# A change to a kernel

A Trainium2 kernel in raw Bass. Each change is traced through the code before it is run; then its result is given, and at the end why.

## The inputs

From the reference program:

~~~python
D_MODEL = 1024
BATCH = 1
SEQ = 512
DEPTH = 2
CONV_WIDTH = D_MODEL
CONV_K = 3
HEAD_DIM = 64
V_HEAD_DIM = 2 * HEAD_DIM
N_DIFF_HEADS = D_MODEL // V_HEAD_DIM
QK_WIDTH = N_DIFF_HEADS * 2 * HEAD_DIM
ATTN_WIDTH = N_DIFF_HEADS * V_HEAD_DIM
ROT_DIM = HEAD_DIM // 4
ROPE_THETA = 500000.0
Q_BLOCK = 128
D_FF = ((8 * D_MODEL // 3 + 255) // 256) * 256
NORM_EPS = 1e-6
N_BRANCHES = 2
IN_WIDTH = 3 * CONV_WIDTH + 2 * QK_WIDTH + ATTN_WIDTH + N_BRANCHES * D_MODEL
kernel_name = "hybrid_gated_conv_diffattn_macaron_encoder"
_drawn_inputs = setup_inputs
def setup_inputs(seed: int = 0) -> dict:
    key = jax.random.key(seed)
    ks = jax.random.split(key, 14)
    nrm = jax.random.normal
    D = D_MODEL
    return {
        "x": nrm(ks[0], (BATCH, SEQ, D), jnp.float32),
        "w_in": nrm(ks[1], (DEPTH, D, IN_WIDTH), jnp.float32) * D ** -0.5,
        "b_gate": nrm(ks[2], (DEPTH, N_BRANCHES * D), jnp.float32) * 0.01,
        "conv_w": nrm(ks[3], (DEPTH, CONV_K, CONV_WIDTH), jnp.float32) * CONV_K ** -0.5,
        "w_conv_out": nrm(ks[4], (DEPTH, CONV_WIDTH, D), jnp.float32) * CONV_WIDTH ** -0.5,
        "w_attn_out": nrm(ks[5], (DEPTH, ATTN_WIDTH, D), jnp.float32) * ATTN_WIDTH ** -0.5,
        "lam_vec": nrm(ks[6], (DEPTH, 4, HEAD_DIM), jnp.float32) * 0.1,
        "subln_w": 1.0 + 0.02 * nrm(ks[7], (DEPTH, V_HEAD_DIM), jnp.float32),
        "w_o": nrm(ks[8], (DEPTH, D, D), jnp.float32) * D ** -0.5,
        "ffn1_w13": nrm(ks[9], (DEPTH, D, 2 * D_FF), jnp.float32) * D ** -0.5,
        "ffn1_w2": nrm(ks[10], (DEPTH, D_FF, D), jnp.float32) * D_FF ** -0.5,
        "ffn2_w13": nrm(ks[11], (DEPTH, D, 2 * D_FF), jnp.float32) * D ** -0.5,
        "ffn2_w2": nrm(ks[12], (DEPTH, D_FF, D), jnp.float32) * D_FF ** -0.5,
        "norm_w": 1.0 + 0.02 * nrm(ks[13], (DEPTH, 6, D), jnp.float32),
    }
def setup_inputs(seed=0):
    import zlib
    import numpy as np
    out = dict(_drawn_inputs(seed))
    spreads = {}
    factors = {'b_gate': 8.0, 'subln_w': 3.994}
    for name, (base, spread) in spreads.items():
        noise = np.random.default_rng([zlib.crc32(name.encode()), seed]).standard_normal(out[name].shape)
        drawn = base * np.exp(spread * noise) if base else spread * noise
        out[name] = __import__('jax').numpy.asarray(drawn.astype(out[name].dtype))
    for name, factor in factors.items():
        out[name] = (out[name] * factor).astype(out[name].dtype)
    return out
~~~

## The kernel

This version passes the check below. Parts that the changes do not touch are left out, as marked.

~~~python
import math
import numpy as np
import concourse.bass as bass
from concourse import mybir
from contextlib import ExitStack
DEPTH = 2
D = 1024
T = 512
DFF = 2816
HEADS = 8
P = 128
KT = D // P
FT = DFF // P
UP = FT // 2
TT = T // P
# ... lines 16 to 18 left out
STAGE = 2048
FFN = 2 * UP + UP
PAIRS = HEADS // 2
ATT = 6
MIX = ATT * PAIRS + 4 * 4 + 4
STAGES = 2 * FFN + MIX
M0 = FFN
GC0 = M0 + ATT * PAIRS
CO0 = GC0 + 4
AO0 = CO0 + 4
GA0 = AO0 + 4
WO0 = GA0 + 4
F20 = M0 + MIX
# ... lines 32 to 37 stand in the diff
    f32, f32r, i32 = mybir.dt.float32, mybir.dt.float32r, mybir.dt.int32
    ALU, ACT, AX = mybir.AluOpType, mybir.ActivationFunctionType, mybir.AxisListType
    ds = bass.ds
    with ExitStack() as ctx:
        def sb(name, shape, dt=f32):
            return ctx.enter_context(nc.sbuf_tensor(name, shape, dt))
        def sem(name):
            return ctx.enter_context(nc.semaphore(name))
# ... lines 46 to 48 left out
        yw = sb("yw", [P, KT, T])
        hid = sb("hid", [P, FT, T])
        raw = sb("raw", [P, 2, STAGE])
        wh = sb("wh", [P, 2, STAGE], f32r)
        wl = sb("wl", [P, 2, STAGE], f32r)
# ... lines 54 to 59 left out
        vh = sb("vh", [P, TT, 2, P], f32r)
        vl = sb("vl", [P, TT, 2, P], f32r)
        cosT = sb("cosT", [P, T])
        sinT = sb("sinT", [P, T])
# ... lines 64 to 70 stand in the diff
        bg = sb("bg", [P, DEPTH, 2, KT])
        cw = sb("cw", [P, DEPTH, 3, KT])
        sub = sb("sub", [P, DEPTH])
        lamc = sb("lamc", [P, 2, DEPTH])
        nlam = sb("nlam", [P, DEPTH])
        lsum = sb("lsum", [P, 2 * DEPTH])
        lexp = sb("lexp", [P, 2 * DEPTH])
        rv = sb("rv", [P, TT])
        rt = sb("rt", [P, TT])
        ry = sb("ry", [P, TT])
# ... lines 81 to 84 left out
        rtall = sb("rtall", [P, TT])
        gz, th, uz = yw[:, 0:2, :], yw[:, 2:4, :], yw[:, 4:6, :]
        zq, zk, shuf = yw[:, 0:2, :], yw[:, 2:4, :], yw[:, 4:6, :]
        pm = yw[:, 6:8, :]
        convb = hid[:, 18:20, :]
        att = hid[:, 16:18, :]
        cu = hid[:, 20:22, :]
        gatez = hid[:, 16:18, :]
        gateth = hid[:, 18:20, :]
# ... lines 94 to 107 stand in the diff
        y_scaled, co_read, ao_read = sem("y_scaled"), sem("co_read"), sem("ao_read")
        z_ready, q_hi, qk_lo = sem("z_ready"), sem("q_hi"), sem("qk_lo")
        v_hi, v_lo = sem("v_hi"), sem("v_lo")
# ... lines 111 to 117 stand in the diff
        N_CONST = 10
# ... lines 119 to 126 stand in the diff
                    .then_inc(w_loaded[slot], 16)
            def wide_src(w, L, col):
                return w[L, :, ds(col, 256)].rearrange("(k p) c -> p k c", p=P)
            def deep_src(w, L, row):
                return w[L, ds(row, 2 * P), :].rearrange("(k p) c -> p k c", p=P)
            def ffn(L, s0, w13, w2):
                a = s0 % 2
                with sp.Fori(0, UP) as i:
                    load(L, s0 + i * 2, a, wide_src(w13, L, i * 256))
                    load(L, s0 + i * 2 + 1, 1 - a, wide_src(w13, L, i * 256 + DFF))
                s1 = s0 + 2 * UP
                with sp.Fori(0, UP // 2) as i:
# ... lines 139 to 141 left out
            def four(L, s0, src):
                for n in range(4):
                    load(L, s0 + n, (s0 + n) % 2, src(n))
            with sp.Fori(0, DEPTH) as L:
                ffn(L, 0, ffn1_w13, ffn1_w2)
                with sp.Fori(0, PAIRS) as i:
                    for n, first in enumerate((3 * D, 4 * D, 5 * D, 0, D, 2 * D)):
                        load(L, M0 + i * ATT + n, (M0 + n) % 2, wide_src(w_in, L, i * 256 + first))
                four(L, GC0, lambda n: wide_src(w_in, L, 6 * D + n * 256))
                four(L, CO0, lambda n: deep_src(w_conv_out, L, n * 2 * P))
                four(L, AO0, lambda n: deep_src(w_attn_out, L, n * 2 * P))
                four(L, GA0, lambda n: wide_src(w_in, L, 7 * D + n * 256))
# ... lines 154 to 160 stand in the diff
        def _(pool):
# ... lines 162 to 184 stand in the diff
                    act.wait_ge(w_used, L * STAGES + s - 1)
                for q, v in ready:
                    act.wait_ge(q, v)
# ... lines 188 to 210 stand in the diff
                a = s0 % 2
                G = (L * 2 + w) * UP
                pre(L, n)
                def step(i, s, last, first=False):
# ... lines 215 to 217 left out
                    if first:
# ... lines 219 to 222 left out
                step(0, s0, False, first=True)
                with act.Fori(1, UP - 1) as i:
                    step(i, s0 + i * 2, False)
                step(UP - 1, s0 + 2 * (UP - 1), True)
                s1 = s0 + 2 * UP
                with act.Fori(0, (UP - 3) // 2) as i:
# ... lines 229 to 239 stand in the diff
                split(L, 0, 0, first=True)
                split(L, 1, 1, first=True)
                ffn(L, 0, 0, 0)
                split(L, M0, 1)
                post(L, 0)
                split(L, M0 + 1, 0)
                pre(L, 1)
                def qk(A, hh):
                    act.wait_ge(z_ready, A * 2 + 2)
                    if hh:
                        act.wait_ge(s_ready, A * 8 + 4)
                    act.activation(qh[:, :], zq[:, hh, :], ACT.Copy)
                    act.activation(kh[0:HD, 0, :], zk[0:HD, hh, :], ACT.Copy)
                    act.activation(kh[HD:P, 1, :], zk[HD:P, hh, :], ACT.Copy).then_inc(q_hi, 1)
                def softmax(A, j):
                    act.wait_ge(s_max, A * 8 + j + 1)
                    for c in range(2):
                        act.activation(pm[:, c, :], PS[:, SC + c, :], ACT.Exp, bias=nmx[:, j % 2, c:c + 1], scale=SCALE,
                                       accum_out=psums[:, j % 2, c:c + 1]).then_inc(s_exp, 1)
                def a_evac(A, j):
                    act.wait_ge(a_tr, A * 8 + j + 1)
                    if j % 4 == 0:
                        act.wait_ge(pv, A * 2 + j // 4 + CREDIT)
                    act.activation(aT[:, 0, :, (j % 4) * P:(j % 4 + 1) * P],
                                   PS[:, TR, :].rearrange("p (k q) -> p k q", q=P), ACT.Copy).then_inc(a_hi, 1)
                def v_split(i, s):
                    act.wait_ge(w_used, L * STAGES + s + 1)
                    for t in range(TT):
                        ins = act.activation(vh[:, t, :, :], PS[:, t // 2, (t % 2) * 256:(t % 2 + 1) * 256]
                                             .rearrange("p (h d) -> p h d", d=P), ACT.Copy, scale=rtall[:, t:t + 1])
                    ins.then_inc(v_hi, 1)
                def o_evac(A, i, hh):
                    act.wait_ge(pv, A * 2 + hh + 1 + CREDIT)
                    act.activation(sq[:, 1, :], PS[:, OB, :], ACT.Square)
                    act.activation(hid[:, ds(i * 2 + 8 + hh, 1), :], PS[:, OB, :].unsqueeze(1), ACT.Copy).then_inc(o_sq, 1)
# ... lines 275 to 314 left out
                def gate(n, g, t, dst):
                    act.wait_ge(gate_z, L * 8 + 4 * g + t + 1)
                    for j in range(2):
                        ins = act.activation(dst[:, j, :], gatez[:, j, :], ACT.Tanh, scale=0.5,
                                             bias=bg[:, ds(L, 1), g, 2 * t + j])
                    ins.then_inc(gate_th, 1)
# ... lines 321 to 326 left out
                for t in range(4):
                    if t < 2:
                        split(L, CO0 + t + 2, (CO0 + t) % 2, hid[:, 2 * t + 4:2 * t + 6, :], [(conv_done, L * PAIRS + t + 3)])
                    else:
                        split(L, CO0 + t + 2, (CO0 + t) % 2, hid[:, 2 * t + 4:2 * t + 6, :], [(o_done, L * HEADS + 2 * t - 2 + CREDIT)])
                for t in range(2):
                    split(L, AO0 + t + 2, (AO0 + t) % 2, hid[:, 2 * t + 12:2 * t + 14, :], [(o_done, L * HEADS + 2 * t + 6 + CREDIT)])
                split(L, AO0 + 4, AO0 % 2)
                for m in range(KT):
                    act.wait_ge(y_ready, L * (5 * KT) + 2 * KT + m + 1)
                    act.activation(hid[:, 8 + m, :], PS[:, m, :], ACT.Copy, scale=0.5).then_inc(ao_read, 1)
# ... lines 338 to 344 left out
                for t in range(3):
                    if t < 2:
                        split(L, WO0 + t + 2, (WO0 + t) % 2, hid[:, 2 * t + 4:2 * t + 6, :], [(m_ready, L * 4 + t + 3)])
                    else:
                        split(L, F20, F20 % 2)
                post(L, 1)
                split(L, F20 + 1, (F20 + 1) % 2)
                ffn(L, 1, F20, 2)
# ... lines 353 to 361 stand in the diff
                pe.matmul(PS[:, bank, :], hi, xlo, start=False, stop=False)
                return pe.matmul(PS[:, bank, :], lo, xhi, start=False, stop=stop)
            def wide_ops(L, s, slot, ordinal, banks, norm=None):
                def step(k, j):
                    def run():
                        if k == 0 and j == 0:
                            pe.wait_ge(w_lo, L * STAGES + s + (RAW_CREDIT + 1))
                            pe.wait_ge(wide_read, L * WIDE + ordinal + (READ_CREDIT - 1))
                        if norm is not None and j == 0:
                            pe.wait_ge(xw_ready, L * (3 * KT) + norm * KT + k + 1)
                        mm = product(banks + j, slot, k * 256 + j * P, xh[:, k, :], xl[:, k, :], k == 0, k == KT - 1)
                        if k == KT - 1 and j == 1:
                            mm.then_inc(w_used, 1)
                    return run
                return [step(k, j) for k in range(KT) for j in range(2)]
            def wide_stage(*a, **kw):
# ... lines 378 to 395 stand in the diff
                    ops.pop(0)()
                    ops.pop(0)()
                for k in range(KT):
                    go(a)
# ... lines 400 to 407 left out
            def deep_stage(L, s, slot, first, last, bank_free=None, y=None):
                pe.wait_ge(w_lo, L * STAGES + s + (RAW_CREDIT + 1))
                for m in (list(range(KT)) if last or bank_free is None else [4, 5, 6, 7, 0, 1, 2, 3]):
                    if bank_free is not None:
                        bank_free(m)
                    for kk in range(2):
                        mm = product(m, slot, kk * D + m * P, jit[:, slot, 0, kk, :], jit[:, slot, 1, kk, :],
                                     first and kk == 0, last and kk == 1)
                    if last:
                        mm.then_inc(y_ready, 1)
                if last:
                    pe.drain()
                    pe.sem_inc(w_used, 1)
                else:
                    mm.then_inc(w_used, 1)
# ... lines 423 to 440 left out
            with pe.Fori(0, DEPTH) as L:
# ... lines 442 to 445 left out
                def v_ops(L, s, slot, ordinal):
                    def step(t, k0):
                        def run():
                            if t == 0 and k0 == 0:
                                pe.wait_ge(w_lo, L * STAGES + s + (RAW_CREDIT + 1))
                                pe.wait_ge(wide_read, L * WIDE + ordinal + (READ_CREDIT - 1))
                            o = PS[:, t // 2, (t % 2) * 256:(t % 2 + 1) * 256]
                            for k in (k0, k0 + 1):
# ... lines 454 to 456 left out
                                mm = pe.matmul(o, xl[:, k, t * P:(t + 1) * P], hi, start=False, stop=(k == KT - 1))
                            if t == TT - 1 and k0 == KT - 2:
                                mm.then_inc(w_used, 1)
                        return run
                    return [step(t, k0) for t in range(TT) for k0 in range(0, KT, 2)]
                def stage_ops(i, n):
                    s, slot, o = M0 + i * ATT + n, (M0 + n) % 2, o0 + i * ATT + n
# ... lines 464 to 467 left out
                def scores(A, j):
                    hh, qt = j // 4, j % 4
                    if qt == 0:
                        pe.wait_ge(qk_lo, A * 2 + hh + 1)
                    pe.wait_ge(s_exp, A * 16 + 2 * j + CREDIT)
                    q = slice(qt * P, (qt + 1) * P)
                    for c in range(2):
                        pe.matmul(PS[:, SC + c, :], qh[:, q], kh[:, c, :], start=True, stop=False)
                        pe.matmul(PS[:, SC + c, :], qh[:, q], kl[:, c, :], start=False, stop=False)
                        mm = pe.matmul(PS[:, SC + c, :], ql[:, q], kh[:, c, :], start=False, stop=True)
                    mm.then_inc(s_ready, 1)
                def a_transpose(A, j):
                    pe.wait_ge(a_ready, A * 8 + j + 1)
                    pe.wait_ge(a_lo, A * 8 + j + CREDIT)
                    for kt in range(TT):
                        mm = pe.transpose(PS[:, TR, kt * P:(kt + 1) * P], att[:, j % 2, kt * P:(kt + 1) * P], ident[:, :])
                    mm.then_inc(a_tr, 1)
                def values(A, hh):
                    pe.wait_ge(a_lo, A * 8 + 4 * hh + 4 + CREDIT)
                    pe.wait_ge(v_lo, A + 1)
                    pe.wait_ge(o_done, A * 2 + hh + CREDIT)
                    for kt in range(TT):
                        pe.matmul(PS[:, OB, :], vh[:, kt, hh, :], aT[:, 0, kt, :], start=(kt == 0), stop=False)
                        pe.matmul(PS[:, OB, :], vh[:, kt, hh, :], aT[:, 1, kt, :], start=False, stop=False)
                        mm = pe.matmul(PS[:, OB, :], vl[:, kt, hh, :], aT[:, 0, kt, :], start=False, stop=(kt == TT - 1))
                    mm.then_inc(pv, 1)
                def out_stat(A, hh):
                    pe.wait_ge(o_sq, A * 2 + hh + 1)
                    for t in range(TT):
# ... lines 497 to 504 stand in the diff
                    for j in range(8):
                        scores(A, j)
                        work(flow, 6)
                        if j == 5:
# ... lines 509 to 515 left out
                def tail(i, flow):
                    A = L * PAIRS + i
# ... lines 518 to 533 left out
                for t in range(4):
                    def gates_read(m):
                        if m == 0:
                            pe.wait_ge(wide_read, L * WIDE + o1 + 4 + READ_CREDIT)
                        if m == 4:
                            pe.wait_ge(o_done, L * HEADS + HEADS + CREDIT)
# ... lines 540 to 553 left out
                norm_wide(L, 3)
                ffn(L, F20, o1 + 8, 2)
        @block.vector
        def _(dve):
# ... lines 558 to 569 stand in the diff
            dve.tensor_tensor(sub[:, :], sub[:, :], lamc[:, 1, :], ALU.mult)
            lv = lamv.rearrange("p (l a b d) -> p (l a) b d", l=DEPTH, a=2, b=2)
            prod = hid[:, 1, 0:DEPTH * 2 * HD].rearrange("p (l d) -> p l d", d=HD)
            dve.tensor_tensor(prod, lv[:, :, 0, :], lv[:, :, 1, :], ALU.mult)
            dve.drain()
            dve.tensor_reduce(lsum[:, :], prod, AX.X, ALU.add).then_inc(lam_sum, 1)
            dve.wait_ge(lam_exp, 1)
            le = lexp[:, :].rearrange("p (l a) -> p l a", a=2)
            dve.tensor_tensor(nlam[:, :], le[:, :, 1], le[:, :, 0], ALU.subtract)
            dve.drain()
            dve.tensor_tensor(nlam[:, :], nlam[:, :], lamc[:, 0, :], ALU.subtract).then_inc(params, 1)
            dve.drain()
            def rsqrt(bank_cols, count, done):
                dve.tensor_scalar(rv[:, :], bank_cols, 1.0 / count, EPS, ALU.mult, ALU.add)
                dve.drain()
# ... lines 585 to 602 stand in the diff
                dve.tensor_tensor(wl[:, slot, :], raw[:, slot, :], wh[:, slot, :].bitcast(f32), ALU.subtract).then_inc(w_lo, 1)
            def x_lo(L, n, k):
# ... lines 605 to 628 stand in the diff
                dve.tensor_tensor(dst, PS[:, bank:bank + 2, :], rows(rpre[:, :]), ALU.mult).then_inc(done, 1)
            def used(L, s):
                dve.wait_ge(w_used, L * STAGES + s + 1)
# ... lines 632 to 639 stand in the diff
                    scaled(gz, 0, wide_read)
                    dve.drain()
                    dve.sem_inc(gz_ready, 1)
                    if not first:
# ... lines 644 to 648 left out
                    dve.scalar_tensor_tensor(out=gz, in0=th, scalar=1.0, in1=gz, op0=ALU.add, op1=ALU.mult)
                    dve.drain()
                    dve.scalar_tensor_tensor(out=hid[:, ds(i * 2, 2), :], in0=gz, scalar=0.5, in1=uz,
                                             op0=ALU.mult, op1=ALU.mult).then_inc(h_ready, 1)
                    dve.drain()
                step(0, s0, False, first=True)
                with dve.Fori(1, UP - 1) as i:
                    step(i, s0 + i * 2, False)
                step(UP - 1, s0 + 2 * (UP - 1), True)
                s1 = s0 + 2 * UP
                with dve.Fori(0, (UP - 3) // 2) as i:
                    split(L, s1 + i * 2 + 2, a, hid[:, ds(i * 4 + 4, 2), :])
# ... lines 661 to 676 stand in the diff
                    dve.tensor_tensor(shuf, shuf, rows(sinT[:, :]), ALU.mult)
                    dve.tensor_tensor(z, z, rows(cosT[:, :]), ALU.mult)
                    dve.drain()
                    dve.tensor_tensor(z, z, shuf, ALU.add).then_inc(z_ready, 1)
                    dve.drain()
                def qk(A, hh):
                    dve.wait_ge(q_hi, A * 2 + hh + 1)
                    dve.tensor_tensor(ql[:, :], zq[:, hh, :], qh[:, :].bitcast(f32), ALU.subtract)
                    dve.tensor_tensor(kl[0:HD, 0, :], zk[0:HD, hh, :], kh[0:HD, 0, :].bitcast(f32), ALU.subtract)
                    dve.tensor_tensor(kl[HD:P, 1, :], zk[HD:P, hh, :], kh[HD:P, 1, :].bitcast(f32), ALU.subtract) \
                       .then_inc(qk_lo, 1)
                def row_max(A, j):
                    dve.wait_ge(s_ready, A * 8 + j + 1)
                    dve.tensor_reduce(mx[:, :], PS[:, SC:SC + 2, :], AX.X, ALU.max)
                    dve.drain()
                    dve.tensor_scalar(nmx[:, j % 2, :], mx[:, :], -SCALE, None, ALU.mult).then_inc(s_max, 1)
                def combine(A, j):
                    dve.wait_ge(s_exp, A * 16 + 2 * j + 2 + CREDIT)
                    dve.reciprocal(rsum[:, :], psums[:, j % 2, :])
                    dve.drain()
                    if j >= 2:
                        dve.wait_ge(a_tr, A * 8 + j - 1)
                    dve.tensor_scalar(att[:, j % 2, :], pm[:, 1, :], rsum[:, 1:2], nlam[:, ds(L, 1)], ALU.mult, ALU.mult)
                    dve.drain()
                    dve.scalar_tensor_tensor(out=att[:, j % 2, :], in0=pm[:, 0, :], scalar=rsum[:, 0:1], in1=att[:, j % 2, :],
                                             op0=ALU.mult, op1=ALU.add).then_inc(a_ready, 1)
                def a_evac(A, j):
                    dve.wait_ge(a_hi, A * 8 + j + 1)
                    sl = slice((j % 4) * P, (j % 4 + 1) * P)
                    dve.tensor_tensor(aT[:, 1, :, sl], PS[:, TR, :].rearrange("p (k q) -> p k q", q=P),
                                      aT[:, 0, :, sl].bitcast(f32), ALU.subtract).then_inc(a_lo, 1)
                def v_split(A):
                    dve.wait_ge(v_hi, A + 1)
                    for t in range(TT):
                        ins = dve.scalar_tensor_tensor(
                            out=vl[:, t, :, :], in0=PS[:, t // 2, (t % 2) * 256:(t % 2 + 1) * 256].rearrange("p (h d) -> p h d", d=P),
                            scalar=rtall[:, t:t + 1], in1=vh[:, t, :, :].bitcast(f32), op0=ALU.mult, op1=ALU.subtract)
# ... lines 714 to 720 stand in the diff
                    dve.scalar_tensor_tensor(out=o, in0=o, scalar=sub[:, ds(L, 1)], in1=PS[:, OB, :].unsqueeze(1),
                                             op0=ALU.mult, op1=ALU.mult).then_inc(o_done, 1)
                def conv(i):
                    yc2 = hid[:, ds(i * 2, 2), :]
                    dve.tensor_tensor(cu, cu, yc2, ALU.mult)
                    dve.drain()
                    for n in (1, 0, 2):
                        for hh in range(2):
                            w3 = cw[:, ds(L, 1), n, ds(i * 2 + hh, 1)]
                            u = cu[:, hh:hh + 1, :]
                            yc = hid[:, ds(i * 2 + hh, 1), :]
                            if n == 1:
                                dve.tensor_scalar(yc, u, w3, None, ALU.mult)
                                continue
                            to, of = (slice(1, T), slice(0, T - 1)) if n == 0 else (slice(0, T - 1), slice(1, T))
                            dve.scalar_tensor_tensor(out=yc[:, :, to], in0=u[:, :, of], scalar=w3, in1=yc[:, :, to],
                                                     op0=ALU.mult, op1=ALU.add)
                        dve.drain()
                    dve.tensor_tensor(yc2, yc2, convb, ALU.mult).then_inc(conv_done, 1)
                    dve.drain()
                def qkv(i, first=False):
# ... lines 742 to 758 stand in the diff
                    combine(A, 0)
                    row_max(A, 1)
                    combine(A, 1)
# ... lines 762 to 767 left out
                    qk(A, 1)
                    used(L, s)
                    scaled(convb, 2, wide_read)
# ... lines 771 to 777 stand in the diff
                    row_max(A, 6)
                    a_evac(A, 4)
                    combine(A, 6)
                    used(L, s + 1)
                    scaled(hid[:, ds(i * 2, 2), :], 0, wide_read)
                    out_norm(A, 0)
                    row_max(A, 7)
# ... lines 785 to 801 stand in the diff
                    attend(i)
                    qkv(i + 1)
                attend(PAIRS - 1)
                for t in range(4):
                    used(L, GC0 + t)
                    dve.wait_ge(gate_th, L * 8 + t + CREDIT)
                    scaled(gatez, 2 * (t % 2), wide_read)
# ... lines 809 to 815 stand in the diff
                    split(L, CO0 + t + 2, (CO0 + t) % 2, hid[:, 2 * t + 4:2 * t + 6, :])
                dve.wait_ge(gate_th, L * 8 + 4 + CREDIT)
                for m in range(KT):
                    dve.wait_ge(y_ready, L * (5 * KT) + KT + m + 1)
                    dve.scalar_tensor_tensor(out=hid[:, m, :], in0=yw[:, m, :], scalar=1.0, in1=PS[:, m, :],
                                             op0=ALU.add, op1=ALU.mult).then_inc(co_read, 1)
# ... lines 822 to 828 left out
                for t in range(4):
                    used(L, GA0 + t)
                    scaled(gatez, 2 * (t % 2), wide_read)
                    dve.drain()
                    dve.sem_inc(gate_z, 1)
# ... lines 834 to 837 left out
                    dve.wait_ge(gate_th, L * 8 + 5 + t + CREDIT)
                    dve.scalar_tensor_tensor(out=gateth, in0=gateth, scalar=1.0, in1=hid[:, 8 + 2 * t:10 + 2 * t, :],
                                             op0=ALU.add, op1=ALU.mult)
                    dve.drain()
                    dve.scalar_tensor_tensor(out=hid[:, 2 * t:2 * t + 2, :], in0=hid[:, 2 * t:2 * t + 2, :], scalar=0.5,
                                             in1=gateth, op0=ALU.mult, op1=ALU.add).then_inc(m_ready, 1)
                    dve.drain()
                for t in range(3):
                    if t < 2:
# ... lines 847 to 855 stand in the diff
    inv = (np.float32(500000.0) ** (-np.arange(0, rot, 2, dtype=np.float32) / np.float32(rot))).astype(np.float32)
    ang = np.arange(T, dtype=np.float32)[None, :] * inv[:, None]
    cos, sin = np.cos(ang).astype(np.float32), np.sin(ang).astype(np.float32)
    C, S = np.ones((P, T), np.float32), np.zeros((P, T), np.float32)
# ... lines 860 to 863 left out
def kernel(**inputs):
# ... lines 865 to 868 left out
    init = [0.8 - 0.6 * math.exp(-0.3 * l) for l in range(DEPTH)]
    lam_const = np.broadcast_to(np.array(init + [1.0 - v for v in init], np.float32), (P, 2 * DEPTH))
    def columns(v):
        return v.reshape(-1, P).T
    arrays = {
        "xT": a["x"][0].T, "w_in": a["w_in"], "w_conv_out": a["w_conv_out"], "w_attn_out": a["w_attn_out"],
        "w_o": a["w_o"], "ffn1_w13": a["ffn1_w13"], "ffn1_w2": a["ffn1_w2"], "ffn2_w13": a["ffn2_w13"],
        "ffn2_w2": a["ffn2_w2"], "norm_wT": columns(a["norm_w"]), "b_gateT": columns(a["b_gate"]),
        "conv_wT": columns(a["conv_w"]), "sublnT": columns(a["subln_w"]), "lam_vec": a["lam_vec"],
# ... lines 878 to 886 left out
~~~

## The check

Each version is built for the chip and then run in the instruction-level simulator with its race detector on. The run must end, and the outputs must be finite and agree with the reference within bounds. A version can fail by a data race, a semaphore race, a deadlock, NaN or inf, wrong values, a read of memory that it has not written, or a refusal by the build. The simulator fills memory that was never written with NaN and refuses most reads of bytes that still belong to an earlier tile.

## Change 1, to the kernel above

~~~diff
--- before.py
+++ after.py
@@ -32,6 +32,8 @@
 WIDE = 2 * 2 * UP + ATT * PAIRS + 8
 RAW_CREDIT = 2
 READ_CREDIT = 2
+LAST_ORDER = (0, 1, 3, 2, 5, 7, 4, 6)
+POOL_SUMS = 5
 CREDIT = 1
 def encoder_kernel(nc, xT, w_in, w_conv_out, w_attn_out, w_o, ffn1_w13, ffn1_w2, ffn2_w13, ffn2_w2,
                    norm_wT, b_gateT, conv_wT, sublnT, lam_vec, ropeC, ropeS, ident_in, lam_const, out):
@@ -64,7 +66,6 @@
         rpre = sb("rpre", [P, T])
         acc = sb("acc", [P, T])
         sq = sb("sq", [P, 2, T])
-        diag = sq[:, 0, :].rearrange("p (t c) -> p t c", c=P)
         ones = sb("ones", [P, P])
         ident = sb("ident", [P, P])
         nw = sb("nw", [P, DEPTH, 6, KT])
@@ -94,14 +95,17 @@
         lamv = hid[:, 0, 0:DEPTH * 4 * HD]
         PS = ctx.enter_context(nc.psum_tensor("PS", [P, 8, T], f32))
         SC, TR, OB = 4, 6, 7
-        consts_in, x_in, y_out = sem("consts_in"), sem("x_in"), sem("y_out")
+        small_in, tables_in, y_out = sem("small_in"), sem("tables_in"), sem("y_out")
+        x_in = [sem(f"x_in{k}") for k in range(KT)]
         cleared, params = sem("cleared"), sem("params")
         lam_sum, lam_exp = sem("lam_sum"), sem("lam_exp")
         w_loaded = [sem("w_loaded0"), sem("w_loaded1")]
         w_hi, w_lo, w_used = sem("w_hi"), sem("w_lo"), sem("w_used")
-        x_ready, x_hi, xw_ready = sem("x_ready"), sem("x_hi"), sem("xw_ready")
-        sq_ready, acc_done = sem("sq_ready"), sem("acc_done")
-        stat, diag_ready, wide, r_ready = sem("stat"), sem("diag_ready"), sem("wide"), sem("r_ready")
+        u_ready = sem("u_ready")
+        x_new = [sem("x_even"), sem("x_odd")]
+        x_hi, xw_ready = sem("x_hi"), sem("xw_ready")
+        sq_ready, acc_done, acc_ready = sem("sq_ready"), sem("acc_done"), sem("acc_ready")
+        stat, rt_ready, wide, r_ready = sem("stat"), sem("rt_ready"), sem("wide"), sem("r_ready")
         wide_read = sem("wide_read")
         gz_ready, th_ready, h_ready = sem("gz_ready"), sem("th_ready"), sem("h_ready")
         y_ready = sem("y_ready")
@@ -111,7 +115,7 @@
         s_ready, s_max, s_exp = sem("s_ready"), sem("s_max"), sem("s_exp")
         a_ready = sem("a_ready")
         a_tr, a_hi, a_lo = sem("a_tr"), sem("a_hi"), sem("a_lo")
-        pv, o_sq, o_stat, o_diag, o_wide, o_done = (sem("pv"), sem("o_sq"), sem("o_stat"), sem("o_diag"),
+        pv, o_sq, o_stat, o_rt, o_wide, o_done = (sem("pv"), sem("o_sq"), sem("o_stat"), sem("o_rt"),
                                                     sem("o_wide"), sem("o_done"))
         conv_done = sem("conv_done")
         gate_z, gate_th, m_ready = sem("gate_z"), sem("gate_th"), sem("m_ready")
@@ -119,8 +123,6 @@
         block = ctx.enter_context(nc.Block())
         @block.sync
         def _(sp):
-            for k in range(KT):
-                sp.dma_start(x[:, k, :], xT[k * P:(k + 1) * P, :]).then_inc(x_in, 16)
             def load(L, s, slot, src):
                 sp.wait_ge(w_lo, L * STAGES + s + (RAW_CREDIT - 1))
                 sp.dma_start(raw[:, slot, :].rearrange("p (k c) -> p k c", c=src.shape[-1]), src) \
@@ -154,7 +156,7 @@
                 four(L, WO0, lambda n: deep_src(w_o, L, n * 2 * P))
                 ffn(L, F20, ffn2_w13, ffn2_w2)
             for k in range(KT):
-                sp.wait_ge(x_ready, DEPTH * 3 * KT - KT + k + 1 + CREDIT)
+                sp.wait_ge(x_new[k % 2], DEPTH * (3 * KT // 2) + k // 2 + 1)
                 sp.dma_start(out[k * P:(k + 1) * P, :], x[:, k, :]).then_inc(y_out, 16)
             sp.wait_ge(y_out, 16 * KT)
         @block.gpsimd
@@ -162,23 +164,56 @@
             pool.memset(ones[:, :], 1.0).then_inc(cleared, 1)
             for t in (kh, kl):
                 pool.memset(t[:, :, :].bitcast(f32), 0.0).then_inc(cleared, 1)
-            def sums(L, n):
-                for k in range(1, KT - 1):
-                    pool.wait_ge(sq_ready, L * (6 * KT) + n * KT + k + 1)
-                    if k > 1:
-                        pool.wait_ge(acc_done, L * 36 + n * 6 + k - 1)
-                    pool.tensor_tensor(acc[:, :], acc[:, :], sq[:, k % 2, :], ALU.add).then_inc(acc_done, 1)
+            def split(L, s, slot, after=False):
+                if after:
+                    pool.wait_ge(w_lo, L * STAGES + s + RAW_CREDIT)
+                pool.wait_ge(w_hi, L * STAGES + s + 1)
+                pool.tensor_tensor(wl[:, slot, :], raw[:, slot, :], wh[:, slot, :].bitcast(f32), ALU.subtract) \
+                    .then_inc(w_lo, 1)
+            def update(L, n, k, order=range(KT)):
+                pool.wait_ge(u_ready, L * (3 * KT) + n * KT + order.index(k) + 1)
+                pool.wait_ge(x_in[k], 16)
+                pool.tensor_tensor(x[:, k, :], x[:, k, :], yw[:, k, :], ALU.add).then_inc(x_new[1], 1)
+            def add(L, n, k, src):
+                pool.wait_ge(sq_ready, L * (6 * KT) + n * KT + k + 1)
+                if k > 1:
+                    pool.wait_ge(acc_done, L * (6 * POOL_SUMS) + n * POOL_SUMS + k - 1)
+                pool.tensor_tensor(acc[:, :], acc[:, :], src, ALU.add).then_inc(acc_done, 1)
+            def pre(L, n):
+                for step in (1, 3, -1, 5, -2, -3, 7, -4, -5):
+                    if step > 0:
+                        update(L, n, step)
+                    else:
+                        add(L, 2 * n, -step, yw[:, -step, :])
+            def post(L, n):
+                for k in range(1, POOL_SUMS + 1):
+                    add(L, 2 * n + 1, k, sq[:, k % 2, :])
             with pool.Fori(0, DEPTH) as L:
-                with pool.Fori(0, 6) as n:
-                    sums(L, n)
+                split(L, 0, 0, after=True)
+                pre(L, 0)
+                post(L, 0)
+                split(L, M0 + 1, (M0 + 1) % 2, after=True)
+                pre(L, 1)
+                with pool.Fori(0, ATT * PAIRS // 2) as i:
+                    split(L, M0 + 2 + i * 2, M0 % 2)
+                    split(L, M0 + 3 + i * 2, (M0 + 1) % 2)
+                post(L, 1)
+                split(L, F20 + 1, (F20 + 1) % 2, after=True)
+                pre(L, 2)
+                post(L, 2)
+            for k in range(1, KT, 2):
+                update(DEPTH, 0, k, LAST_ORDER)
         @block.scalar
         def _(act):
-            for dst, src in ((nw, norm_wT), (bg, b_gateT), (cw, conv_wT), (sub, sublnT), (lamc, lam_const),
-                             (cosT, ropeC), (sinT, ropeS), (ident, ident_in)):
+            for dst, src in ((nw, norm_wT), (bg, b_gateT), (cw, conv_wT), (sub, sublnT), (lamc, lam_const)):
                 flat = dst[:, :] if len(dst.shape) == 2 else dst[:].rearrange(
                     "p a b -> p (a b)" if len(dst.shape) == 3 else "p a b c -> p (a b c)")
-                act.dma_start(flat, src[:, :]).then_inc(consts_in, 16)
-            act.dma_start(lamv, lam_vec.rearrange("l a d -> (l a d)").partition_broadcast(P)).then_inc(consts_in, 16)
+                act.dma_start(flat, src[:, :]).then_inc(small_in, 16)
+            act.dma_start(lamv, lam_vec.rearrange("l a d -> (l a d)").partition_broadcast(P)).then_inc(small_in, 16)
+            for k in range(KT):
+                act.dma_start(x[:, k, :], xT[k * P:(k + 1) * P, :]).then_inc(x_in[k], 16)
+            for dst, src in ((ident, ident_in), (cosT, ropeC), (sinT, ropeS)):
+                act.dma_start(dst[:, :], src[:, :]).then_inc(tables_in, 16)
             def split(L, s, slot, src=None, ready=(), first=False):
                 act.wait_ge(w_loaded[slot], L * (8 * STAGES) + s * 8 + (16 - 8 * slot))
                 if not first:
@@ -188,23 +223,23 @@
                 if src is not None:
                     act.activation(jit[:, slot, 0, :, :], src, ACT.Copy)
                 act.activation(wh[:, slot, :], raw[:, slot, :], ACT.Copy).then_inc(w_hi, 1)
-            def square(L, n, k, src):
-                if k >= 3:
-                    act.wait_ge(acc_done, L * 36 + n * 6 + k - 2)
-                act.activation(acc[:, :] if k == 0 else sq[:, k % 2, :], src, ACT.Square).then_inc(sq_ready, 1)
+            def square(k, src, dst):
+                act.activation(acc[:, :] if k == 0 else dst, src, ACT.Square).then_inc(sq_ready, 1)
             def pre(L, n):
                 for k in range(KT):
-                    act.wait_ge(x_ready, L * (3 * KT) + ((n - 1) * KT + k + 1 if n else 0) + CREDIT)
+                    act.wait_ge(x_new[k % 2], L * (3 * KT // 2) + n * KT // 2 + k // 2 + 1)
                     act.activation(xh[:, k, :], x[:, k, :], ACT.Copy, scale=nw[:, ds(L, 1), 2 * n, k]).then_inc(x_hi, 1)
-                    square(L, 2 * n, k, x[:, k, :])
+                    square(k, x[:, k, :], yw[:, k, :])
             def rms(L, n):
-                act.wait_ge(wide, L * 6 + 2 * n + 1)
+                act.wait_ge(wide, L * 6 + 2 * n + 1 + CREDIT)
                 act.activation(rpre[:, :], PS[:, 5, :], ACT.Copy).then_inc(r_ready, 1)
             def post(L, n):
                 y0 = (0, 3 * KT, 4 * KT)[n]
                 for m in range(KT):
                     act.wait_ge(y_ready, L * (5 * KT) + y0 + m + 1)
-                    square(L, 2 * n + 1, m, PS[:, m, :])
+                    if m >= 3:
+                        act.wait_ge(acc_done, L * (6 * POOL_SUMS) + (2 * n + 1) * POOL_SUMS + m - 2)
+                    square(m, PS[:, m, :], sq[:, m % 2, :])
                     act.activation(yw[:, m, :], PS[:, m, :], ACT.Copy, scale=nw[:, ds(L, 1), 2 * n + 1, m]) \
                        .then_inc(y_scaled, 1)
             def ffn(L, w, s0, n):
@@ -229,11 +264,10 @@
                     split(L, s1 + i * 2 + 2, a, hid[:, ds(i * 4 + 4, 2), :], [(h_ready, G + i * 2 + 3)])
                     split(L, s1 + i * 2 + 3, 1 - a, hid[:, ds(i * 4 + 6, 2), :], [(h_ready, G + i * 2 + 4)])
                 split(L, s1 + UP - 1, a, hid[:, FT - 2:FT, :], [(h_ready, G + UP)])
-            for credited in (s_exp, gate_th):
+            for credited in (s_exp, gate_th, y_scaled):
                 act.sem_inc(credited, CREDIT)
             act.wait_ge(lam_sum, 1)
             act.activation(lexp[:, :], lsum[:, :], ACT.Exp).then_inc(lam_exp, 1)
-            act.wait_ge(x_in, 16 * KT)
             act.wait_ge(params, 1)
             act.wait_ge(cleared, 3)
             with act.Fori(0, DEPTH) as L:
@@ -353,9 +387,9 @@
                 post(L, 2)
         @block.tensor
         def _(pe):
-            pe.wait_ge(consts_in, 16 * 9)
+            for credited in (pv, wide):
+                pe.sem_inc(credited, CREDIT)
             pe.wait_ge(cleared, 3)
-            pe.sem_inc(pv, CREDIT)
             def product(bank, slot, off, xhi, xlo, start, stop):
                 hi, lo = wh[:, slot, off:off + P], wl[:, slot, off:off + P]
                 pe.matmul(PS[:, bank, :], hi, xhi, start=start, stop=False)
@@ -378,18 +412,19 @@
                 for op in wide_ops(*a, **kw):
                     op()
             def norm_stat(L, n):
-                pe.wait_ge(acc_done, L * 36 + n * 6 + 6)
+                pe.wait_ge(acc_ready, L * 6 + n + 1)
                 for t in range(TT):
-                    pe.matmul(PS[:, 4, t:t + 1], acc[:, t * P:(t + 1) * P], ones[:, 0:1], start=(t == 0), stop=False,
-                              skip_group_check=True)
-                pe.wait_ge(sq_ready, L * (6 * KT) + n * KT + KT)
+                    mm = pe.matmul(PS[:, 4, t:t + 1], acc[:, t * P:(t + 1) * P], ones[:, 0:1], start=True, stop=True)
+                mm.then_inc(stat, 1)
+            def spread(bank, done):
                 for t in range(TT):
-                    mm = pe.matmul(PS[:, 4, t:t + 1], sq[:, 1, t * P:(t + 1) * P], ones[:, 0:1], start=False,
-                                   stop=(t == TT - 1), skip_group_check=True)
-                mm.then_inc(stat, 1)
+                    mm = pe.matmul(PS[:, bank, t * P:(t + 1) * P], ry[:, t:t + 1].to_broadcast([P, P]), ident[:, :],
+                                   start=True, stop=True)
+                mm.then_inc(done, 1)
             def norm_wide(L, n):
-                pe.wait_ge(diag_ready, L * 6 + n + 1)
-                pe.matmul(PS[:, 5, :], ones[:, :], diag[:, :, :], start=True, stop=True).then_inc(wide, 1)
+                pe.wait_ge(rt_ready, L * 6 + n + 1)
+                pe.wait_ge(tables_in, 16 * 3)
+                spread(5, wide)
             def first_pair(L, s, ordinal, n):
                 a, b = (wide_ops(L, s + q, (s + q) % 2, ordinal + q, 2 * q, norm=n) for q in range(2))
                 def go(ops):
@@ -497,8 +532,8 @@
                         mm = pe.matmul(PS[:, OB, t:t + 1], sq[:, 1, t * P:(t + 1) * P], ones[:, 0:1], start=True, stop=True)
                     mm.then_inc(o_stat, 1)
                 def out_wide(A, hh):
-                    pe.wait_ge(o_diag, A * 2 + hh + 1)
-                    pe.matmul(PS[:, OB, :], ones[:, :], diag[:, :, :], start=True, stop=True).then_inc(o_wide, 1)
+                    pe.wait_ge(o_rt, A * 2 + hh + 1)
+                    spread(OB, o_wide)
                 def attend(i):
                     A = L * PAIRS + i
                     flow = stage_ops(i, 3) + stage_ops(i, 4) + stage_ops(i, 5)
@@ -558,12 +593,14 @@
             for _ in range(RAW_CREDIT):
                 dve.memset(rv[:, :], 0.0).then_inc(w_lo, 1)
                 dve.drain()
-            for credited in (a_lo, o_done, x_ready):
+            for credited in (a_lo, o_done):
                 dve.sem_inc(credited, CREDIT)
             for _ in range(READ_CREDIT):
                 dve.drain()
                 dve.memset(rv[:, :], 0.0).then_inc(wide_read, 1)
-            dve.wait_ge(consts_in, 16 * 9)
+            dve.memset(yw[:, :, :], 0.0)
+            dve.memset(PS[:, 5, :], 0.0)
+            dve.wait_ge(small_in, 16 * 6)
             for n in (1, 5):
                 dve.tensor_scalar(nw[:, :, n, :], nw[:, :, n, :], 0.5, None, ALU.mult)
             dve.tensor_scalar(bg[:, :, :, :], bg[:, :, :, :], 0.5, None, ALU.mult)
@@ -585,18 +622,19 @@
                 dve.tensor_scalar(rt[:, :].bitcast(i32), rv[:, :].bitcast(i32), 1, None, ALU.logical_shift_right)
                 dve.drain()
                 dve.tensor_scalar(ry[:, :].bitcast(i32), rt[:, :].bitcast(i32), -1.0, float(0x5F3759DF), ALU.mult, ALU.add)
-                for _ in range(3):
+                for step in range(3):
                     dve.drain()
                     dve.tensor_tensor(rt[:, :], ry[:, :], ry[:, :], ALU.mult)
                     dve.drain()
                     dve.scalar_tensor_tensor(out=rt[:, :], in0=rt[:, :], scalar=-0.5, in1=rv[:, :], op0=ALU.mult, op1=ALU.mult)
                     dve.drain()
-                    dve.scalar_tensor_tensor(out=ry[:, :], in0=rt[:, :], scalar=1.5, in1=ry[:, :], op0=ALU.add, op1=ALU.mult)
+                    ins = dve.scalar_tensor_tensor(out=ry[:, :], in0=rt[:, :], scalar=1.5, in1=ry[:, :], op0=ALU.add,
+                                                   op1=ALU.mult)
+                ins.then_inc(done, 1)
                 dve.drain()
-                dve.tensor_tensor(diag[:, :, :], ident[:, :].unsqueeze(1).to_broadcast([P, TT, P]),
-                                  ry[:, :].unsqueeze(2).to_broadcast([P, TT, P]), ALU.mult).then_inc(done, 1)
-                dve.drain()
-            def split(L, s, slot, src=None):
+            def split(L, s, slot, src=None, after=False):
+                if after:
+                    dve.wait_ge(w_lo, L * STAGES + s + RAW_CREDIT)
                 dve.wait_ge(w_hi, L * STAGES + s + 1)
                 if src is not None:
                     dve.tensor_tensor(jit[:, slot, 1, :, :], src, jit[:, slot, 0, :, :].bitcast(f32), ALU.subtract)
@@ -605,24 +643,40 @@
                 dve.wait_ge(x_hi, L * (3 * KT) + n * KT + k + 1)
                 dve.scalar_tensor_tensor(out=xl[:, k, :], in0=x[:, k, :], scalar=nw[:, ds(L, 1), 2 * n, k],
                                          in1=xh[:, k, :].bitcast(f32), op0=ALU.mult, op1=ALU.subtract).then_inc(xw_ready, 1)
-            def pre_rms(L, n):
-                dve.wait_ge(stat, L * 6 + 2 * n + 1)
-                rsqrt(PS[:, 4, 0:TT], D, diag_ready)
-            def post(L, n, s=None):
-                dve.wait_ge(stat, L * 6 + 2 * n + 2)
-                rsqrt(PS[:, 4, 0:TT], D, diag_ready)
-                dve.wait_ge(wide, L * 6 + 2 * n + 2)
-                dve.wait_ge(y_scaled, L * (3 * KT) + n * KT + KT)
+            def norm(L, n, squares):
+                dve.wait_ge(acc_done, L * (6 * POOL_SUMS) + (n + 1) * POOL_SUMS)
+                for q in range(2):
+                    dve.wait_ge(sq_ready, L * (6 * KT) + n * KT + KT - 1 + q)
+                    ins = dve.tensor_tensor(acc[:, :], acc[:, :], squares[q], ALU.add)
+                    if q == 0:
+                        dve.drain()
+                ins.then_inc(acc_ready, 1)
+                dve.wait_ge(stat, L * 6 + n + 1)
+                rsqrt(PS[:, 4, 0:TT], D, rt_ready)
+            def pre_norm(L, n):
+                norm(L, 2 * n, (yw[:, KT - 2, :], yw[:, KT - 1, :]))
+            def post_norm(L, n):
+                norm(L, 2 * n + 1, (sq[:, 0, :], sq[:, 1, :]))
+            def due(L, n, k):
+                if k == 0:
+                    dve.wait_ge(wide, L * 6 + 2 * n + CREDIT)
+                    dve.wait_ge(y_scaled, L * (3 * KT) + n * KT + CREDIT)
+                dve.tensor_tensor(yw[:, k, :], PS[:, 5, :], yw[:, k, :], ALU.mult).then_inc(u_ready, 1)
+            def add(k):
+                dve.wait_ge(x_in[k], 16)
+                dve.tensor_tensor(x[:, k, :], x[:, k, :], yw[:, k, :], ALU.add).then_inc(x_new[k % 2], 1)
+            def update(L, n, s=None):
                 for k in range(KT):
-                    dve.tensor_tensor(yw[:, k, :], PS[:, 5, :], yw[:, k, :], ALU.mult)
-                    dve.drain()
-                    dve.tensor_tensor(x[:, k, :], x[:, k, :], yw[:, k, :], ALU.add).then_inc(x_ready, 1)
-                    if k == 1 and s is not None:
-                        split(L, s, s % 2)
-                    if k and n < 2:
-                        x_lo(L, n + 1, k - 1)
-                if n < 2:
-                    x_lo(L, n + 1, KT - 1)
+                    due(L, n, k)
+                    if k % 2 == 0:
+                        dve.drain()
+                        add(k)
+                    else:
+                        if k == 1 and s is not None:
+                            split(L, s, s % 2, after=True)
+                    if k:
+                        x_lo(L, n, k - 1)
+                x_lo(L, n, KT - 1)
             def rows(t):
                 return t.unsqueeze(1).to_broadcast([P, 2, T])
             def scaled(dst, bank, done):
@@ -632,8 +686,8 @@
             def ffn(L, w, s0, n):
                 a = s0 % 2
                 G = (L * 2 + w) * UP
-                pre_rms(L, n)
-                split(L, s0 + 2, a)
+                pre_norm(L, n)
+                split(L, s0 + 2, a, after=True)
                 def step(i, s, last, first=False):
                     used(L, s)
                     dve.wait_ge(r_ready, L * 3 + n + 1)
@@ -661,16 +715,13 @@
                     split(L, s1 + i * 2 + 3, 1 - a, hid[:, ds(i * 4 + 6, 2), :])
                 split(L, s1 + UP - 1, a, hid[:, FT - 2:FT, :])
             with dve.Fori(0, DEPTH) as L:
-                split(L, 0, 0)
-                split(L, 1, 1)
-                for k in range(KT):
-                    x_lo(L, 0, k)
+                update(L, 0, 1)
                 ffn(L, 0, 0, 0)
                 split(L, M0, 1)
-                post(L, 0, M0 + 1)
-                def rope(z, bank, after):
+                post_norm(L, 0)
+                update(L, 1)
+                def rope(z, bank):
                     scaled(z, bank, wide_read)
-                    after()
                     dve.drain()
                     dve.stream_shuffle(shuf, z, list(range(8, 16)) + list(range(8)) + list(range(16, 32)))
                     dve.drain()
@@ -714,7 +765,7 @@
                     ins.then_inc(v_lo, 1)
                 def out_norm(A, hh):
                     dve.wait_ge(o_stat, A * 2 + hh + 1)
-                    rsqrt(PS[:, OB, 0:TT], P, o_diag)
+                    rsqrt(PS[:, OB, 0:TT], P, o_rt)
                 def out_scale(A, i, hh):
                     dve.wait_ge(o_wide, A * 2 + hh + 1)
                     o = hid[:, ds(i * 2 + 8 + hh, 1), :]
@@ -742,17 +793,15 @@
                     A, s = L * PAIRS + i, M0 + i * ATT
                     used(L, s)
                     if first:
-                        split(L, s + 2, M0 % 2)
                         dve.wait_ge(r_ready, L * 3 + 2)
-                    rope(zq, 0, lambda: None if first else split(L, s + 2, M0 % 2))
+                    rope(zq, 0)
                     used(L, s + 1)
-                    rope(zk, 2, lambda: split(L, s + 3, (M0 + 1) % 2))
+                    rope(zk, 2)
                     qk(A, 0)
                     used(L, s + 2)
                     v_split(A)
                     dve.drain()
                     dve.sem_inc(wide_read, 1)
-                    split(L, s + 4, M0 % 2)
                 def attend(i):
                     A, s = L * PAIRS + i, M0 + i * ATT + 3
                     row_max(A, 0)
@@ -771,7 +820,6 @@
                     row_max(A, 4)
                     a_evac(A, 2)
                     combine(A, 4)
-                    split(L, s + 2, (M0 + 3) % 2)
                     row_max(A, 5)
                     a_evac(A, 3)
                     combine(A, 5)
@@ -785,17 +833,15 @@
                     a_evac(A, 5)
                     combine(A, 7)
                     out_scale(A, i, 0)
-                    split(L, s + 3, M0 % 2)
                     a_evac(A, 6)
                     used(L, s + 2)
                     scaled(cu, 2, wide_read)
-                    split(L, s + 4, (M0 + 1) % 2)
                     a_evac(A, 7)
                     dve.drain()
                     conv(i)
                     out_norm(A, 1)
                     out_scale(A, i, 1)
-                pre_rms(L, 1)
+                pre_norm(L, 1)
                 dve.tensor_copy(rtall[:, :], ry[:, :])
                 qkv(0, first=True)
                 with dve.Fori(0, PAIRS - 1) as i:
@@ -809,7 +855,7 @@
                     dve.drain()
                     dve.sem_inc(gate_z, 1)
                     if t < 2:
-                        split(L, GC0 + t + 2, (GC0 + t) % 2)
+                        split(L, GC0 + t + 2, (GC0 + t) % 2, after=(t == 0))
                     else:
                         split(L, GC0 + t + 2, (GC0 + t) % 2, hid[:, 2 * t - 4:2 * t - 2, :])
                 for t in range(3):
@@ -847,9 +893,15 @@
                         split(L, WO0 + t + 2, (WO0 + t) % 2, hid[:, 2 * t + 4:2 * t + 6, :])
                     else:
                         split(L, F20, F20 % 2)
-                post(L, 1, F20 + 1)
+                post_norm(L, 1)
+                update(L, 2)
                 ffn(L, 1, F20, 2)
-                post(L, 2)
+                post_norm(L, 2)
+            for k in LAST_ORDER:
+                due(DEPTH, 0, k)
+                if k % 2 == 0:
+                    dve.drain()
+                    add(k)
 def rope_tables():
     rot = HD // 4
     half = rot // 2
~~~

### Trace

1. The diff in order.
 - Constants: `LAST_ORDER`, `POOL_SUMS = 5`. The `diag` alias of `sq[:, 0, :]` goes.
 - Semaphores: `small_in`, `tables_in`, `x_in[k]`, `u_ready`, `x_new[2]`, `acc_ready`, `rt_ready` and `o_rt` replace the older set.
 - Sync: the x loads leave; the output stores wait on `x_new`.
 - Pool: gains weight splits (`raw`, `wh`, `wl`, `w_lo`), odd-column x updates, and five sums instead of six.
 - Scalar: issues all input DMAs. `pre` squares go to `yw[:, k, :]`. Credit is added to `y_scaled`, and `rms` waits one more.
 - Tensor: credit on `wide`; `norm_stat` reads only `acc` into bank 4; `spread` uses a broadcast of `ry` against `ident` into bank 5 or 7.
 - Vector: clears `yw` and bank 5. `norm` adds the last two squares, `update` runs at the head of each block, and many splits leave. A tail over `LAST_ORDER` follows the loop.

2. DMA counts. `small_in` gets nw, bg, cw, sub, lamc and lamv, which is 6 × 16 = 96, matching `wait_ge(small_in, 16 * 6)`. `tables_in` gets three, 48, matching `16 * 3`. Both waits ask for the full total, which the Trainium skill's DMA page requires. Does Vector read `cosT` with no wait of its own? `rope` follows `r_ready >= L * 3 + 2`, from Scalar's `rms` after `wide`, from the PE after `wait_ge(tables_in, 48)`. It is ordered. `ident` is first read in `spread`, after the same wait. `ones` is covered by `cleared >= 3` (ones, kh, kl).

3. `w_lo` now has two incrementing engines. Can increments overtake? Vector posts 2 credits. Pool stage 0 waits `w_lo >= 2`. Vector stage 1 uses `after=True`, needing 3, so pool's increment has landed. `s0 + 2` = 2 waits for 4. Vector runs to M0 = 33. Pool 34 waits for 34 + 2 = 36, i.e. splits 0..33. The pool loop covers M0+2+2i and M0+3+2i for i = 0..11: 35..58, ending at GC0+1 since GC0 = 57. The removed Vector splits were, per pair, offsets 2, 3, 4 (qkv) and 5, 6, 7 (attend), again M0+2..M0+25. Vector GC0+2 has `after=(t == 0)`. F20 is Vector, F20+1 is pool with `after`, F20+2 is Vector with `after`. Pool's stage 0 at L = 1 waits STAGES + 2. Every hand-over is ordered, so no wait sees unordered increments.

4. Slots and overwrites: M0+2 = 35 has slot 1 = `M0 % 2`. Pool writes `wl` only after `w_hi >= s + 1`; Scalar's split waited `w_used >= L * STAGES + s - 1`, so the PE has finished stage s−2. The first splits of L = 1 skip that wait, but Scalar's `post(L, 2)` has waited for all eight final `y_ready`, posted in the last deep stage. `raw` is reloaded only after `w_lo` confirms stage s−2.

5. Update, L = 0, n = 0. `due` waits `wide >= 1` and `y_scaled >= 1`, met by credits; bank 5 and `yw` are zero from the memsets, and intervening drains order them. It writes 0 and raises `u_ready` to 1. `add(0)` waits `x_in[0] >= 16` and raises `x_new[0]`. For k = 1 pool waits `u_ready >= 2` and `x_in[1]`, then raises `x_new[1]`. Even columns come from Vector alone, odd from pool alone, so each semaphore has one source. Per layer each gets 3 × 4 = 12, matching `3 * KT // 2`; n = 1 starts at 4, matching `n * KT // 2`.

6. Is `due` correct for a middle call? L = 1, n = 2: `wide >= 6 + 4 + 1` = 11. Credit 1, six from layer 0 and four norms (0..3) of layer 1 make 11. `y_scaled >= 24 + 16 + 1` = 41 is two posts plus a layer plus credit. `rms` for n = 2 waits 6 + 4 + 1 + 1 = 12, norm 4. For the tail, `wide >= 13` means all twelve norms.

7. Could the pool sequence (1, 3, −1, 5, −2, −3, 7, −4, −5) deadlock? Add 1 needs Scalar at k = 1, which needs pool update 1. Add 2 needs Vector's x 2; Vector reaches it after `x_lo(0)` and `x_lo(1)`, needing `x_hi` 1 and 2, available. Add 3 needs update 3, issued; add 5 needs update 5, issued. Vector's split of stage 1 sits at k = 1 and needs pool's stage 0 split, which precedes `pre`. Pool 34 needs Scalar's split after `post(L, 0)`, whose `m >= 3` waits are fed by pool's `post` placed before it. Pool's 35..58 follow `pre(L, 1)`, so `pre_norm` is not held back. No cycle appears in the printed lines.

8. Accumulation. The base is 6 × 5 = 30 per layer. Norm n: pool adds k = 1..5, Vector waits `(n + 1) * 5`, then adds 6 at `sq_ready >= n*8 + 7` and 7 at +8. In post, 6 is in `sq[:, 0, :]` and 7 in `sq[:, 1, :]`, agreeing with `(sq[:, 0, :], sq[:, 1, :])`. Scalar at m = 7 waits for 5 sums, so add 5 has released `sq[:, 1]`; at m = 6 for 4. Vector's two adds are separated by a drain and the last increments `acc_ready`. The next write of `acc` at k = 0 follows `x_new` (behind `wide`) or `y_ready`, both behind the PE's read.

9. Squares in `yw[:, k, :]`: is an x update still reading it? Scalar waits `x_new[k % 2]`, raised by that very add. Is it overwritten too soon? Pool reads 1..5 and Vector 6, 7 before `acc_ready`; `gz` or `zq` is written only after `pre_norm`, so it is safe. `yw[0]` is not squared into.

10. `ry` is now read by the PE and is a single buffer. Does a later `rsqrt` overwrite it during `spread`? After `pre_norm`, Vector waits `r_ready`. After `post_norm`, the next `due` waits `wide`. After `out_norm(A, 0)`, `out_scale(A, i, 0)` waits `o_wide` before `out_norm(A, 1)`. All close. The value is out[m, q] = Σ ry[k, t]·ident[k, q] = ry[q, t], as `diag` gave. Operands are fp32 SBUF, output fp32 and 128 columns in one bank. Each `start=True` clears bits, not finished data, by the Trainium skill's PSUM page.

11. Bank conflicts. `norm_stat` dropped `sq_ready`, but `acc_ready` follows `sq_ready` 8, by which Scalar has read banks 4 and 5. Only bank 7's scaling read may remain, while the PE writes 4. `spread(5)` follows `rt_ready`. Banks 0..3 are rewritten after `xw_ready`, behind `due`'s `y_scaled` wait. In `update`, Vector's reads of bank 5 end before `pre_norm`.

12. Pool operands: all SBUF, equal shapes, no PSUM. Its output to f32r `wl` is new for this engine; the Trainium skill does not say whether that dtype is refused there. Vector's identical form gives no proof, so a small risk remains.

13. Tail: indices of 1, 3, 5, 7 in `LAST_ORDER` are 1, 2, 4, 5, rising in pool's order; evens come 0, 2, 4, 6. Stores wait for 24 + k//2 + 1, matching. Space does not grow.

14. No fault is found. The riskiest new access is pool's write of `wl` with the shared count `w_lo`, closed by the `after` waits and by `w_hi`; next is the PE's read of `ry`, closed by `wide`, `r_ready` and `o_wide`. The forecast is a pass, the residue being the f32r output on pool and omitted lines.

Verdict before the run: it passes the check (chance of passing: 83 in 100).

### Result

The version passed the check.

## Why change 1 passed

A near version failed with a semaphore race:

~~~text
SemaphoreRace: DVE (I-7788) increments semaphore 122:x_odd from 26 to 27 and is not ordered after SP (I-475)'s wait for it >= 26, which can be met by Pool (I-805) (incremented it to 26) and also by this update: on hardware the wait may pass after either.
~~~

From that version to this one:

~~~diff
--- before.py
+++ after.py
@@ -33,4 +33,5 @@
 RAW_CREDIT = 2
 READ_CREDIT = 2
+LAST_ORDER = (0, 1, 3, 2, 5, 7, 4, 6)
 POOL_SUMS = 5
 CREDIT = 1
@@ -170,6 +171,6 @@
                 pool.tensor_tensor(wl[:, slot, :], raw[:, slot, :], wh[:, slot, :].bitcast(f32), ALU.subtract) \
                     .then_inc(w_lo, 1)
-            def update(L, n, k):
-                pool.wait_ge(u_ready, L * (3 * KT) + n * KT + k + 1)
+            def update(L, n, k, order=range(KT)):
+                pool.wait_ge(u_ready, L * (3 * KT) + n * KT + order.index(k) + 1)
                 pool.wait_ge(x_in[k], 16)
                 pool.tensor_tensor(x[:, k, :], x[:, k, :], yw[:, k, :], ALU.add).then_inc(x_new[1], 1)
@@ -201,6 +202,6 @@
                 pre(L, 2)
                 post(L, 2)
-            for k in (3, 7):
-                update(DEPTH, 0, k)
+            for k in range(1, KT, 2):
+                update(DEPTH, 0, k, LAST_ORDER)
         @block.scalar
         def _(act):
@@ -897,7 +898,7 @@
                 ffn(L, 1, F20, 2)
                 post_norm(L, 2)
-            for k in (0, 1, 3, 2, 5, 4, 7, 6):
+            for k in LAST_ORDER:
                 due(DEPTH, 0, k)
-                if k not in (3, 7):
+                if k % 2 == 0:
                     dve.drain()
                     add(k)
~~~

The riskiest place is `x_new[1]` at the tail. The sync engine waits `DEPTH * (3 * KT // 2) + k // 2 + 1` before storing a column, so the count must identify that column.

The near version let Vector add every column `if k not in (3, 7)`, while Pool updated 3 and 7. Both engines raised `x_odd`. From 24, Vector's column 1 gives 25, Pool's column 3 gives 26 and Vector's column 5 gives 27. The store of column 3 waits for 26. The message names DVE's 26 to 27 as not ordered after that wait: if it lands while Pool's add is pending, the wait passes and column 3 may be stored stale (harm not run).

This version uses `if k % 2 == 0` on Vector and `for k in range(1, KT, 2)` on Pool. Each semaphore then has one source, adding in ascending column order. `order.index(k) + 1` makes Pool wait `u_ready` at offsets 2, 3, 5 and 6, matching the positions of 1, 3, 5 and 7 in `LAST_ORDER`.

The rule behind the message: an increment that a wait does not count, but that can also meet it, must be ordered after that wait or after the increments that it counts. `w_lo`, also raised by two engines, stays ordered through its `after` waits.

On a chip. No chip run of this version is shown, and a pass in the simulator leaves that open.

The trace in hindsight. The forecast was right. Step 5 decided it, with the single source per `x_new`; step 13 confirmed the tail indices, and step 3 closed the other shared count.

Step 7 is false where it says Vector reaches x 2 "after `x_lo(0)` and `x_lo(1)`, needing `x_hi` 1 and 2". In `update`, `add(k)` at k = 2 precedes `x_lo(L, n, 1)`, so only `x_lo(0)` and the first `x_hi` come before it. The absence of a cycle still holds. Step 1 is too wide where it says that Scalar "issues all input DMAs": it issues the x and constant loads, while sync's `load` still fetches the weights.

The result settles step 12's doubt for the build and simulator: Pool's f32r output is accepted. Steps 7 and 14 rested partly on left-out lines.

To carry over. When a change divides updates of one tensor between two engines, list for each semaphore which engine makes every increment, separate tail loops included, and check that each waited count can be reached only once the updates it stands for have been counted.
